# A change to a kernel

A Trainium2 kernel in raw Bass. Each change is traced through the code before it is run; then its result is given, and at the end why.

## The inputs

From the reference program:

~~~python
D_MODEL = 1024
BATCH = 1
SEQ = 512
DEPTH = 1
CHUNK = 64
EPS = 1e-6
FFN_DIM = 2816
GLA_HEADS = 4
GLA_DK = D_MODEL // 2
GLA_DV = D_MODEL
GLA_HK = GLA_DK // GLA_HEADS
GLA_HV = GLA_DV // GLA_HEADS
GLA_GK_RANK = 16
GLA_GATE_NORM = 16.0
SSM_D_INNER = 2 * D_MODEL
SSM_HEADDIM = 64
SSM_HEADS = SSM_D_INNER // SSM_HEADDIM
SSM_GROUPS = 8
SSM_HPG = SSM_HEADS // SSM_GROUPS
SSM_DSTATE = 128
SSM_CONV = 4
SSM_CONV_DIM = SSM_D_INNER + 2 * SSM_GROUPS * SSM_DSTATE
ATT_HEADS = 16
ATT_HD = D_MODEL // ATT_HEADS
ATT_W = ATT_HEADS * ATT_HD
ATT_LEFT_CHUNKS = 8
ATT_MAX_REL = 256
N_BRANCH = 3
IN_SIZES = (GLA_DK, GLA_DK, GLA_DV, GLA_DV, GLA_GK_RANK, SSM_D_INNER, SSM_CONV_DIM, SSM_HEADS, ATT_W, ATT_W, ATT_W, N_BRANCH * D_MODEL)
N_IN = sum(IN_SIZES)
kernel_name = 'hybrid_gla_ssd_chunkattn_macaron'
F32 = jnp.float32
~~~

The reference program's inputs, by name, type and shape:

~~~text
x: float32 [1, 512, 1024]
ffn1_norm: float32 [1, 1024]
ffn1_w_gate: float32 [1, 1024, 2816]
ffn1_w_up: float32 [1, 1024, 2816]
ffn1_w_down: float32 [1, 2816, 1024]
mix_norm: float32 [1, 1024]
w_in: float32 [1, 1024, 15408]
gla_w_gk: float32 [1, 16, 512]
gla_b_gk: float32 [1, 512]
gla_norm: float32 [1, 256]
ssm_conv_w: float32 [1, 4, 4096]
ssm_conv_b: float32 [1, 4096]
ssm_dt_bias: float32 [1, 32]
ssm_A_log: float32 [1, 32]
ssm_D: float32 [1, 32]
ssm_norm: float32 [1, 2048]
attn_rel_bias: float32 [1, 513, 16]
gate_bias: float32 [1, 3072]
w_branch_gla: float32 [1, 1024, 1024]
w_branch_ssm: float32 [1, 2048, 1024]
w_branch_attn: float32 [1, 1024, 1024]
w_out: float32 [1, 1024, 1024]
ffn2_norm: float32 [1, 1024]
ffn2_w_gate: float32 [1, 1024, 2816]
ffn2_w_up: float32 [1, 1024, 2816]
ffn2_w_down: float32 [1, 2816, 1024]
final_norm: float32 [1024]
~~~

## The kernel

This version passes the check below. Parts that the changes do not touch are left out, as marked.

~~~python
from contextlib import ExitStack
import numpy as np
import concourse.bass as bass
from concourse import mybir
F32 = mybir.dt.float32
F32R = mybir.dt.float32r
ALU = mybir.AluOpType
ACT = mybir.ActivationFunctionType
P = 128
T = 512
D = 1024
KT = D // P
FFN = 2816
FT = FFN // P
TT = T // P
# ... lines 16 to 18 left out
NG = 8
HPG = 4
HS = NG * HPG
# ... lines 22 to 35 left out
N_MERGE1 = N_SSM + 6 * NG
# ... lines 37 to 45 left out
W_MERGE1 = W_SSM + 6 * NG
# ... lines 47 to 52 left out
C_ALOG = C_GRP + 6 * NG
# ... lines 54 to 75 left out
ROUND = {
    "scalar": {
        "conv_begun": 4, "conv_tanh": 4, "x_copied": 1, "b_copied": 1, "decay_exp": 1, "z_tanh": 2,
        "ssm_squares": 4, "ssm_scaled_act": 2, "ssm_hi": 2,
        "gla_exp": 1, "gla_kt_copied": 1, "gla_r_tanh": 2, "gla_squares": 4, "gla_hi": 2,
        "att_qk_hi": 4, "att_p": 4, "att_pt_a": 4, "att_hi": 2,
# ... lines 82 to 93 stand in the diff
        "gla_a_done": 1, "gla_kt_turned": 1, "gla_u_done": 2, "gla_o_done": 1, "gla_turned": 1,
        "att_s": 2, "att_s_mid": 2, "att_turned": 4, "att_pv": 2,
    },
}
PER = {name: k for sems in ROUND.values() for name, k in sems.items()}
def after(name, r, j=0):
    return PER[name] * (r + 1) + j + 1
def last(name, r):
    return PER[name] * (r + 1) + PER[name] if not isinstance(r, int) or r >= 0 else PER[name]
def build(nc, a, out):
    ctx = ExitStack()
    with ctx:
        def sb(name, shape, dt=F32, stack=None):
            return (stack or ctx).enter_context(nc.sbuf_tensor(name, shape, dt))
        h = sb("h", [P, KT, T])
        r = ExitStack()
        UH = sb("UH", [P, KT, T], F32R, r)
        UL = sb("UL", [P, KT, T], F32R, r)
        r.close()
        r = ExitStack()
        GH = sb("GH", [P, KT, T], F32R, r)
# ... lines 115 to 122 stand in the diff
        WH01 = sb("WH01", [P, 2 * SLAB + TM_LATER], F32R)
        causal = sb("causal", [P, CH])
        half_gate_bias = sb("half_gate_bias", [P, 3 * KT])
        sb("gap0", [P, 112 - CH - 3 * KT])
# ... lines 127 to 143 left out
        late = ExitStack()
# ... lines 145 to 149 left out
        late.close()
# ... lines 151 to 153 left out
        early = ExitStack()
# ... lines 155 to 159 left out
        early.close()
        early = ExitStack()
        sb("first_gate", [P, T], F32, early)
        cum_rows = sb("cum_rows", [P, 2 * T], F32, early)
        early.close()
# ... lines 165 to 167 left out
        r = ExitStack()
        acc = sb("acc", [P, T], F32, r)
        sq = sb("sq", [P, 4, T], F32, r)
        HH = sb("HH", [P, FT, T], F32R, r)
        HL = sb("HL", [P, FT, T], F32R, r)
        hid = sb("hid", [P, RING, T], F32, r)
        r.close()
        NH = sb("NH", [P, KT, T], F32R)
        NL = sb("NL", [P, KT, T], F32R)
        r = ExitStack()
        w = ExitStack()
        SU = sb("SU", [P, 2 * NG, T], F32, w)
        w.close()
        SL = sb("SL", [P, 2 * NG, T], F32R, r)
        w = ExitStack()
        XT = sb("XT", [P, 2, T], F32, w)
        BT = sb("BT", [P, T], F32, w)
# ... lines 185 to 188 left out
        prep = ExitStack()
        dtv = sb("dtv", [P, T], F32, prep)
        dtw = sb("dtw", [P, 6, P], F32, prep)
        prep.close()
        XDT = sb("XDT", [P, TT, 256], F32, w)
        XTE = sb("XTE", [P, TT, 256], F32, w)
        prep = ExitStack()
        un = sb("un", [P, KT, T], F32, prep)
        prep.close()
        XD = sb("XD", [P, TT, 256], F32, w)
        BK = sb("BK", [P, TT, P], F32, w)
        prep = ExitStack()
        cum_turned = sb("cum_turned", [P, P], F32, prep)
        prep.close()
# ... lines 203 to 206 left out
        Y = sb("Y", [P, TT, 256], F32, w)
# ... lines 208 to 211 left out
        w.close()
        r.close()
        r = ExitStack()
        w = ExitStack()
# ... lines 216 to 225 left out
        w.close()
# ... lines 227 to 229 left out
        w = ExitStack()
# ... lines 231 to 239 left out
        w.close()
        w = ExitStack()
# ... lines 242 to 248 left out
        w.close()
        w = ExitStack()
        MH = sb("MH", [P, KT, T], F32R, w)
        ML = sb("ML", [P, KT, T], F32R, w)
        w.close()
        r.close()
# ... lines 255 to 257 left out
        I34 = ctx.enter_context(nc.psum_tensor("I34", [P, 2 * T], F32))
        kept_rows = nc.dram_tensor("kept_rows", (2, TT * HS, CH), F32, kind="Internal").ap()
        sems = {}
        def sem(name):
            sems[name] = ctx.enter_context(nc.semaphore(name))
            return sems[name]
        slab_landed = [sem(f"slab_landed{s}") for s in range(RING)]
        split_hi, split_lo, slab_done = sem("split_hi"), sem("split_lo"), sem("slab_done")
        g_free = [sem(f"g_free{s}") for s in range(3)]
        gate_scaled, gate_ready, gate_rms, hid_ready, hh_ready, hl_ready = (
            sem("gate_scaled"), sem("gate_ready"), sem("gate_rms"), sem("hid_ready"), sem("hh_ready"), sem("hl_ready"))
        h_updated, squared, acc_updated = sem("h_updated"), sem("squared"), sem("acc_updated")
        acc_clear = sem("acc_clear")
        norm_sums, norm_var, norm_rstd, norm_bc = (
            sem("norm_sums"), sem("norm_var"), sem("norm_rstd"), sem("norm_bc"))
        ut_ready, uh_ready, ul_ready = sem("ut_ready"), sem("uh_ready"), sem("ul_ready")
        rms_ready, raw_taps, z_scaled, z_gated = (
            sem("rms_ready"), sem("raw_taps"), sem("z_scaled"), sem("z_gated"))
        x_landed = [sem(f"x_landed{m}") for m in range(KT)]
        first_landed, first_hi, first_lo, second_hi = (
# ... lines 278 to 284 stand in the diff
        dt_act, dt_dve, dt_pe = sem("dt_act"), sem("dt_dve"), sem("dt_pe")
        rows_turned, rows_copied, rows_kept, rows_landed, decay_bounded = (
            sem("rows_turned"), sem("rows_copied"), sem("rows_kept"), sem("rows_landed"), sem("decay_bounded"))
        gk_act, gk_dve, gk_pe, gk_pool = sem("gk_act"), sem("gk_dve"), sem("gk_pe"), sem("gk_pool")
        bias_landed = [sem(f"bias_landed{s}") for s in range(2)]
        bias_masked = sem("bias_masked")
        taps = sem("taps")
        for group in ROUND.values():
            for name in group:
                sem(name)
        def inc(ins, name):
            return ins.then_inc(sems[name], 1)
        HID0, GATE0, RES0 = 2, 1, 2
        def token_major(n):
            for base, rounds, places in ((N_SSM, NG, (4, 5)), (N_GLA, HG, (1, 2, 4, 5)), (N_ATT, NQ, (4, 5))):
# ... lines 300 to 305 left out
        def update(c):
            bank, k = c % 2, c // 2 % 2
            return (I01, I34)[c // 4][:, bank * T + k * 256:bank * T + (k + 1) * 256]
# ... lines 309 to 315 left out
        def head_psum(e, col, width):
            if col < 2 * T:
                return (I01, I34)[e][:, col:col + width]
# ... lines 319 to 321 left out
        def _(sp):
            slabs = a["slabs"]
            def load(n):
                sp.dma_start(RAW[:, n.slot:n.slot + 1, :],
                             slabs[bass.ds(n.value, 1)].rearrange("s p c -> p s c")
                             ).then_inc(slab_landed[n.slot], 16)
            sp.dma_start(cst[:, 0:C_CONV], a["cst"][:, 0:C_CONV]).then_inc(cst_landed, 16)
            cut = FIRST_PIECE * P
            sp.dma_start(RAW[:, 0, 0:cut], slabs[0, :, 0:cut]).then_inc(first_landed, 16)
            sp.dma_start(RAW[:, 0, cut:SLAB], slabs[0, :, cut:SLAB]).then_inc(slab_landed[0], 16)
            for m in range(X_BY_ACT, KT):
                sp.dma_start(h[:, m, :], a["x"][:, m, :]).then_inc(x_landed[m], 16)
            load(At(1))
            sp.wait_ge(x_landed[KT - 1], 16)
            load(At(2))
            sp.dma_start(cst[:, C_CONV:], a["cst"][:, C_CONV:]).then_inc(cst_rest, 16)
            sp.wait_ge(consts, N_CONSTS)
            for k in range(3):
                sp.dma_start(wgk_raw[32 * k:32 * k + 16, :], a["wgk"]).then_inc(wgk_landed, 16)
            def next_load(n):
                sp.wait_ge(split_lo, n.value - (RING - 1))
                load(n)
            def loads(begin, end):
# ... lines 345 to 347 left out
                with sp.Fori(whole, end // RING) as i:
                    for j in range(RING):
                        next_load(At(j, i, RING))
                for n in range(end // RING * RING, end):
# ... lines 352 to 361 stand in the diff
            next_load(At(ahead))
            move_y(0, (2, 3))
            with sp.Fori(0, NG - 2) as i:
# ... lines 365 to 369 left out
            loads(ahead + 6 * (NG - 2) + 1, N_SLABS)
            for m in range(0, KT, 2):
                sp.wait_ge(out_ready, m + 2)
                sp.dma_start(out[:, m:m + 2, HALVES[0]], h[:, m:m + 2, HALVES[0]]).then_inc(stored, 16)
            for m in range(1, KT, 2):
                sp.wait_ge(out_ready, KT + m + 1)
                sp.dma_start(out[:, m, HALVES[1]], h[:, m, HALVES[1]]).then_inc(stored, 16)
        @block.gpsimd
        def _(pool):
# ... lines 379 to 403 left out
                pool.wait_ge(norm_var, 4 + half_no)
                cols = slice(2 * half_no, 2 * half_no + 2)
                nc.gpsimd.tensor_tensor(rstd4[:, cols], var4[:, cols], minus_half[:, cols], ALU.pow).then_inc(norm_rstd, 1)
# ... lines 407 to 412 stand in the diff
                pool.wait_ge(sems["ssm_scaled_act"], last("ssm_scaled_act", g - 1))
                inc(nc.gpsimd.tensor_tensor(var4[:, 0:TT], ss4[:], four_eps[:], ALU.add), "ssm_var")
                pool.wait_ge(sems["ssm_var"], after("ssm_var", g))
                inc(nc.gpsimd.tensor_tensor(rstd4[:, 0:TT], var4[:, 0:TT], minus_half[:, 0:TT], ALU.pow), "ssm_rstd")
            def gla(hd):
                pool.wait_ge(sems["gla_var"], after("gla_var", hd))
                inc(nc.gpsimd.tensor_tensor(rstd4[:, 0:TT], var4[:, 0:TT], minus_half[:, 0:TT], ALU.pow), "gla_rstd")
            def ffn(f):
# ... lines 421 to 424 left out
                with pool.Fori(0, FT // 3) as i:
# ... lines 426 to 430 left out
            pool.wait_ge(wgk_split, 1)
            nc.gpsimd.tensor_tensor(WGK[32:64, :], wgk_raw[32:64, :], WGK[32:64, :].bitcast(F32),
                                    ALU.subtract).then_inc(wgk_split, 1)
# ... lines 434 to 443 stand in the diff
            for hd in range(HG - 1):
                gla(hd)
            k_last = At(W_GLA + 6 * (HG - 1) + 3)
# ... lines 447 to 455 left out
        def _(pe):
# ... lines 457 to 659 left out
            def ssm_turn(g):
                pe.wait_ge(sems["conv_done"], last("conv_done", g))
                pe.wait_ge(sems["ssm_y"], last("ssm_y", g - 1))
# ... lines 663 to 670 left out
            def ssm_cb_u(g):
# ... lines 672 to 683 left out
                pe.wait_ge(sems["ssm_y"], after("ssm_y", g - 1, 0))
# ... lines 685 to 695 left out
            def ssm_inter(g):
                pe.wait_ge(sems["ssm_chain"], last("ssm_chain", g))
                for c in range(NCH):
                    if c == NCH - 2:
                        pe.wait_ge(sems["m_ready"], after("m_ready", g))
# ... lines 701 to 730 left out
            def output_half(n, wn, half_no, thirds=range(3)):
# ... lines 732 to 735 left out
                ins = blocks(G[:, wn.slot, :], n, half_no * KT, half_no * KT + KT, SH, SL, half_no == 0,
# ... lines 737 to 769 left out
            def ssm_turn_back(g):
                turn_back(Y, I34, ("ssm_scaled", "ssm_scaled_act"), g, "ssm_turned")
# ... lines 772 to 774 left out
            with pe.Fori(1, NG - 1) as i:
# ... lines 776 to 778 left out
            g = NG - 1
# ... lines 780 to 782 left out
            pe.wait_ge(sems["ssm_lo"], last("ssm_lo", 3))
# ... lines 784 to 789 left out
            output_half(n + 3, wn + 3, 0)
            need_slab(n + 4)
            pe.wait_ge(sems["ssm_lo"], last("ssm_lo", NG - 2))
            output_part(n + 4, wn + 1, KT, 2 * KT - 2, SH, SL, False, False)
# ... lines 794 to 800 stand in the diff
                dst = (I01[:, 0:T], I01[:, T:], I34[:, 0:T], I34[:, T:])[hd]
                ins = mm(dst, WGK[:, hd * P:(hd + 1) * P], LR[:], start=True, stop=True)
            ins.then_inc(gk_pe, 1)
            output_part(n + 4, wn + 1, 2 * KT - 2, 2 * KT, SH, SL, False, True, KT - 2)
            output_part(n + 5, wn + 3, 2 * KT - 2, 2 * KT, SH, SL, False, True, KT - 2)
            with pe.Fori(0, 2) as i:
# ... lines 807 to 811 left out
            def gla_a(hd):
# ... lines 813 to 819 left out
                for j in range(TT):
                    ins = nc.tensor.transpose(I34[:, j * P:(j + 1) * P], KT_[:, j * P:(j + 1) * P], ident[:])
# ... lines 822 to 851 left out
            for hd in range(HG - 1):
                project(At(N_GLA + 6 * (hd + 1)), At(W_GLA + 6 * (hd + 1)), GLA_KINDS, {
                    0: lambda: gla_a(hd), 1: lambda: gla_u(hd), 4: lambda: gla_o(hd),
                    8: lambda: turn_back(GO, I34, ("gla_o_ready",), hd, "gla_turned")})
# ... lines 856 to 960 left out
        def _(act):
# ... lines 962 to 968 left out
            A = nc.scalar.activation
# ... lines 970 to 976 left out
            def raw_hi(m, stage):
# ... lines 978 to 982 left out
                A(UH[:, bass.ds(m, 1), :].rearrange("p a t -> p (a t)"), h[:, bass.ds(m, 1), :].rearrange("p a t -> p (a t)"),
                  ACT.Copy, scale=cst[:, bass.ds((C_N1, C_NM, C_N2)[k] + m, 1)]).then_inc(uh_ready, 1)
            def square(m, k, slot, wait=True):
# ... lines 986 to 990 left out
                A(sq[:, slot, :], h[:, bass.ds(m, 1), :].rearrange("p a t -> p (a t)"), ACT.Square).then_inc(squared, 1)
# ... lines 992 to 996 left out
            def ffn(f):
# ... lines 998 to 1000 left out
                def tile(ft, n, t, weights=True):
# ... lines 1002 to 1004 left out
                    A(hid[:, t, :], hid[:, t, :], ACT.Silu).then_inc(gate_ready, 1)
# ... lines 1006 to 1021 left out
                def down(m, n, t):
# ... lines 1023 to 1032 left out
                    if f and isinstance(m, int) and m == KT - 1:
                        act.wait_ge(acc_updated, 8 * 3 + m + 1)
                        for half_no in range(2):
                            act.wait_ge(h_updated, RES0 + 16 + KT + half_no)
                            cols = HALVES[half_no]
                            A(sq[:, t, cols], h[:, m, cols], ACT.Square).then_inc(squared, 1)
# ... lines 1039 to 1045 left out
            def dt_exp():
                act.wait_ge(cst_rest, 16)
                act.wait_ge(dt_dve, DT_ABS)
                A(dtw[:, 2, :], dtw[:, 1, :], ACT.Exp, scale=-1.0).then_inc(dt_act, 1)
                A(minus_a[:], cst[:, C_ALOG:C_ALOG + HS], ACT.Exp).then_inc(dt_act, 1)
# ... lines 1051 to 1062 left out
            def decays_bound(g):
                act.wait_ge(sems["seg_ready"], after("seg_ready", g))
                A(M[:], M[:], ACT.Relu, scale=-1.0).then_inc(decay_bounded, 1)
# ... lines 1066 to 1068 left out
            def decay_exps():
                act.wait_ge(dt_pe, 2)
                flat = SC[:].rearrange("p r h -> p (r h)")
                nc.scalar.copy(flat[:, 24 * HS:28 * HS], I34[:, 0:128]).then_inc(dt_act, 1)
                A(flat[:, 12 * HS:16 * HS], I34[:, 0:128], ACT.Exp).then_inc(dt_act, 1)
                A(flat[:, 8 * HS:12 * HS], I34[:, 128:256], ACT.Exp).then_inc(dt_act, 1)
                for odd, src in enumerate((I34[:, 256:384], I34[:, T:T + 128])):
                    A(SC[:, 16 + odd:24:2, :], src.rearrange("p (c h) -> p c h", h=HS), ACT.Exp).then_inc(dt_act, 1)
            def conv_begin(p, t, n, wn, weights=True):
# ... lines 1078 to 1083 left out
                act.wait_ge(sems["conv_done"], after("conv_done", p, t - 2))
# ... lines 1085 to 1104 left out
            def z_tanh(p, n, wn):
                act.wait_ge(slab_done, n.value + 2)
                act.wait_ge(sems["conv_done"], last("conv_done", p))
# ... lines 1108 to 1110 left out
            def ssm_copy_exp(g, n=None):
                act.wait_ge(sems["xb_turned"], after("xb_turned", g))
                act.wait_ge(sems["ssm_y"], last("ssm_y", g - 1))
                act.wait_ge(sems["group_norm"], after("group_norm", g))
                for rr in range(HPG):
                    ins = A(XD[:, :, rr * CH:(rr + 1) * CH],
                            I01[:].rearrange("p (j c) -> p j c", j=TT)[:, :, rr * CH:(rr + 1) * CH], ACT.Copy,
                            scale=ggrp[:, 2 + rr:3 + rr])
# ... lines 1119 to 1123 left out
            def squares(src, dump, dst, name, g, scale=1.0):
                for j in range(TT):
                    act.wait_ge(sems[name], after(name, g, j - 1))
                    inc(A(dump[:], src(j), ACT.Square, scale=scale, accum_out=dst[:, j:j + 1]), name)
            def ssm_squares(g):
                act.wait_ge(sems["ssm_y"], last("ssm_y", g))
                act.wait_ge(sems["ssm_chain"], last("ssm_chain", g))
                squares(lambda j: Y[:, j, :], ssm_dump, ss4, "ssm_squares", g, 1.0 / 16)
            def ssm_scale(g):
                act.wait_ge(sems["ssm_rstd"], last("ssm_rstd", g))
                for j in range(TT // 2):
                    inc(A(Y[:, j, :], Y[:, j, :], ACT.Copy, scale=rstd4[:, j:j + 1]), "ssm_scaled_act")
            def evict_hi(src, dstH, k0, scale, turned, g, name):
                act.wait_ge(sems[turned], last(turned, g))
                for f in range(2):
                    inc(A(dstH[:, bass.ds(k0 + f, 1), :].rearrange("p a t -> p (a t)"), src[:, f * T:(f + 1) * T],
                          ACT.Copy, scale=scale[f]), name)
            ssm_norm_cols = [ggrp[:, f:f + 1] for f in range(2)]
            gla_norm_cols = [cst[:, C_GN + f:C_GN + f + 1] for f in range(2)]
            def gate_tanh(wn, slot, n, col):
                act.wait_ge(slab_done, n.value + 1)
                A(gate_th[:, slot, :], G[:, wn.slot, :], ACT.Tanh, bias=half_gate_bias[:, bass.ds(col, 1)],
                  scale=0.5).then_inc(g_free[wn.slot], 1)
# ... lines 1147 to 1176 left out
            def ssm_first():
# ... lines 1178 to 1193 left out
                rows_load(0)
                raw_z(n + 4, wn + 4)
                conv_begin(1, 0, n + 6, wn + 6, False)
                ssm_copy_exp(0, n + 8)
                for s in range(2):
                    act.wait_ge(z_scaled, 2 * s + 2)
                    inc(A(Y[:, 2 * s:2 * s + 2, :], ZS[:, 2 * s:2 * s + 2, :], ACT.Tanh, scale=0.5), "z_tanh")
            def ssm_hi(g):
# ... lines 1202 to 1210 stand in the diff
                for f in range(2):
                    inc(A(SH[:, 2 * NG - 2 + f, :], I34[:, f * T:(f + 1) * T], ACT.Copy, scale=ssm_norm_cols[f]), "ssm_hi")
            def ssm_round(p, n, wn, inner, not_last=True):
                first = isinstance(p, int) and p == 1
                for t in range(4):
                    if first and t == 0:
                        hi(n + 3)
                    else:
                        conv_begin(p, t, n + t, wn + t, t > 0)
                    if t == 0 and not first:
                        ssm_copy_exp(inner, n + 3)
                    if first and t == 1:
# ... lines 1223 to 1231 stand in the diff
                decays_bound(p)
                if not_last:
                    rows_load(p + 1)
                z_tanh(p, n + 4, wn + 4)
# ... lines 1236 to 1239 left out
            with act.Fori(0, NG - 3) as i:
                ssm_round(i + 2, At(N_SSM + 12, i, 6), At(W_SSM + 12, i, 6), i + 1)
            ssm_round(NG - 1, At(N_SSM + 6 * (NG - 1)), At(W_SSM + 6 * (NG - 1)), NG - 2, False)
            g = NG - 1
            n, wn = At(N_MERGE1), At(W_MERGE1)
            gate_tanh(wn, 0, n, KT)
            hi(n + 3)
# ... lines 1247 to 1254 stand in the diff
            for s in (6, 7, 8):
                hi(n + s)
            act.preload_act_table_set("natural_log_exp_and_others")
            for hd in range(HG):
                act.wait_ge(gk_dve, 2 * (hd + 1))
                A(EX[:, hd, :], EX[:, hd, :], ACT.Exp, scale=-1.0).then_inc(gk_act, 1)
                act.wait_ge(gk_act, 2 * hd + 1)
                A(EX[:, hd, :], EX[:, hd, :], ACT.Ln, bias=1.0).then_inc(gk_act, 1)
# ... lines 1263 to 1271 left out
            def gla_exps(p):
                act.wait_ge(sems["gla_t"], last("gla_t", p))
                A(EX[:, 0, :], TB[:, 0, :], ACT.Exp, scale=1 / GATE_NORM)
                A(EX[:, 1, :], TB[:, 0, :], ACT.Exp, scale=-1 / GATE_NORM)
                A(EX[:, 2, :], BB[:, p, :], ACT.Exp, scale=1 / GATE_NORM)
                A(EX[:, 3, :], TB[:, 1, :], ACT.Exp, scale=1 / GATE_NORM)
                act.wait_ge(sems["gla_chain"], last("gla_chain", p - 1))
                b_last = BB[:, p, :].rearrange("p (c t) -> p c t", t=CH)[:, :, CH - 1]
                inc(A(EL[:], b_last, ACT.Exp, scale=1 / GATE_NORM), "gla_exp")
            def gla_proj(p, n, wn, inner):
# ... lines 1282 to 1285 left out
                if inner is not None:
                    act.wait_ge(sems["gla_kt_turned"], after("gla_kt_turned", inner))
                    inc(nc.scalar.copy(KK[:].rearrange("p j c -> p (j c)"), I34[:, 0:T]), "gla_kt_copied")
# ... lines 1289 to 1296 left out
                if inner is not None:
                    gla_squares(inner)
# ... lines 1299 to 1301 left out
                for s in range(2):
                    inc(A(GTH[:, s, :], G[:, (wn + 4 + s).slot, :], ACT.Tanh, scale=0.5), "gla_r_tanh")
                hi(n + 7)
                hi(n + 8)
                if inner is not None:
                    evict_hi(I34, GH, 2 * inner, gla_norm_cols, "gla_turned", inner, "gla_hi")
# ... lines 1308 to 1320 left out
            def att_out(q, t, n, wn):
# ... lines 1322 to 1324 left out
                inc(A((AQH, AKH)[kind][:, f, :], G[:, (wn + t).slot, :], ACT.Copy, scale=(ATT_SCALE, 1.0)[kind]),
# ... lines 1326 to 1365 left out
            def merge2_part(nt, kind, n, wn, ahead=True):
# ... lines 1367 to 1370 left out
                if kind == 3:
                    act.wait_ge(m_final, nt + 1)
                    A(MH[:, bass.ds(nt, 1), :].rearrange("p a t -> p (a t)"),
                      merged[:, bass.ds(nt, 1), :].rearrange("p a t -> p (a t)"), ACT.Copy,
                      scale=0.5).then_inc(mh_ready, 1)
# ... lines 1376 to 1418 left out
        def _(dve):
# ... lines 1420 to 1426 left out
            def tile_of(ap, k):
                return ap[:, bass.ds(k, 1), :].rearrange("p a t -> p (a t)")
            def lo(n):
# ... lines 1430 to 1432 left out
                V.tensor_tensor(slab(WL, n), RAW[:, n.slot, :], slab(WH, n).bitcast(F32),
                                ALU.subtract).then_inc(split_lo, 1)
# ... lines 1435 to 1441 left out
            def raw_lo(m, stage):
                dve.wait_ge(uh_ready, 8 * stage + m + 1)
                col = (C_N1, C_NM, None, C_N2)[stage]
                V.scalar_tensor_tensor(tile_of(UL, m), tile_of(h, m), cst[:, bass.ds(col + m, 1)],
                                       tile_of(UH, m).bitcast(F32), ALU.mult, ALU.subtract).then_inc(ul_ready, 1)
# ... lines 1447 to 1449 left out
            def take_rms(k):
                dve.wait_ge(norm_bc, k + 1)
                V.tensor_copy(rms[:], I34[:, 0:T]).then_inc(rms_ready, 1)
# ... lines 1453 to 1476 left out
            def ffn(f):
                n0, nd = (N_FFN1, N_DOWN1) if f == 0 else (N_FFN2, N_DOWN2)
                def tile(ft, n, t):
                    first = isinstance(ft, int) and ft == 0
# ... lines 1481 to 1499 left out
                    V.tensor_tensor(tile_of(HL, ft), hid[:, t, :], tile_of(HH, ft).bitcast(F32),
                                    ALU.subtract).then_inc(hl_ready, 1)
# ... lines 1502 to 1579 left out
            def norm_mixer():
# ... lines 1581 to 1583 left out
                def scaled_lo(m):
                    dve.wait_ge(uh_ready, 16 + m + 1)
                    V.tensor_tensor(NL[:, m, :], un[:, m, :], NH[:, m, :].bitcast(F32),
                                    ALU.subtract).then_inc(ul_ready, 1)
# ... lines 1588 to 1617 left out
                V.tensor_tensor(LR[64:LR_ROWS, :], dtv[64:LR_ROWS, :], LR[64:LR_ROWS, :].bitcast(F32),
                                ALU.subtract).then_inc(lr_ready, 1)
                for m in range(4, KT):
                    scaled_lo(m)
            def conv_consts(p):
                dve.wait_ge(sems["conv_begun"], last("conv_begun", p - 1))
                inc(V.tensor_scalar(gconv[:, 0:20], cst[:, bass.ds(C_CONV + 20 * p, 20)], 0.5, None, ALU.mult), "conv_const")
                dve.wait_ge(sems["conv_const"], after("conv_const", p))
            def group_scalars(g):
                inc(V.tensor_copy(gsc[:], SC[:, 0:24, bass.ds(HPG * g, HPG)]), "group_const")
                dve.wait_ge(sems["group_const"], after("group_const", g))
            def decay_logs(g):
                dve.wait_ge(rows_landed, 32 * (g + 1))
                dve.wait_ge(sems["intra_done"], last("intra_done", g - 1))
                inc(V.tensor_tensor(M[:], cum_rows[:].rearrange("p (j r t) -> p j r t", j=TT, t=CH),
                                    bc(SC[:, 24:28, bass.ds(HPG * g, HPG)], CH), ALU.subtract), "seg_ready")
            def group_norm(g):
                dve.wait_ge(sems["x_copied"], last("x_copied", g - 1))
                inc(V.tensor_copy(ggrp[:, 2:6], cst[:, bass.ds(C_GRP + 6 * g + 2, 4)]), "group_norm")
            def group_gain(g):
# ... lines 1638 to 1660 stand in the diff
            def conv_taps(p, t, n, wn, taps_back=(1, 2, 3)):
                raw = isinstance(p, int) and p == 0
                cv, src = CV[:, t % 2, :], raw_x(t) if raw else G[:, wn.slot, :]
                dve.wait_ge(sems["conv_begun"], after("conv_begun", p, t))
# ... lines 1665 to 1674 left out
            def conv_silu(p, t):
# ... lines 1676 to 1682 left out
                inc(V.scalar_tensor_tensor(dst, TH[:, t % 2, :], 1.0, CV[:, t % 2, :], ALU.add, ALU.mult), "conv_done")
# ... lines 1684 to 1704 left out
            def ssm_m(g):
                dve.wait_ge(sems["cb_masked"], after("cb_masked", g))
                dve.wait_ge(sems["decay_exp"], after("decay_exp", g))
                inc(V.tensor_tensor(M[:], M[:], CBM[:].unsqueeze(2).to_broadcast([P, TT, HPG, CH]), ALU.mult),
                    "m_ready")
            def ssm_chain(g):
# ... lines 1711 to 1713 left out
                for c in range(7):
                    u = update(c)
                    dve.wait_ge(sems["u_done"], after("u_done", g, 0 if c < 4 else 1))
                    if c == 0:
                        inc(V.tensor_copy(SS[:, 1, :], u), "ssm_chain")
                        k += 1
                    else:
                        dve.wait_ge(sems["ssm_chain"], after("ssm_chain", g, k - 1))
                        inc(V.tensor_tensor(heads(ST[:]), heads(SS[:, c, :]), bc(gsc[:, 16 + c, :], CH), ALU.mult),
                            "ssm_chain")
                        k += 1
                        dve.wait_ge(sems["ssm_chain"], after("ssm_chain", g, k - 1))
                        inc(V.tensor_tensor(SS[:, c + 1, :], ST[:], u, ALU.add), "ssm_chain")
                        k += 1
                assert k == PER["ssm_chain"]
            def ssm_y(g):
                dve.wait_ge(sems["inter_done"], after("inter_done", g))
                if not isinstance(g, int) or g > 0:
                    dve.wait_ge(y_blocks, g)
                yf = Y[:].rearrange("p j c -> p (j c)")
                inc(V.tensor_tensor(heads(yf), heads(I34[:]), rows(3), ALU.mult), "ssm_y")
                dve.wait_ge(sems["ssm_y"], after("ssm_y", g, 0))
                dve.wait_ge(sems["intra_done"], after("intra_done", g))
                inc(V.tensor_tensor(yf, yf, I01[:], ALU.add), "ssm_y")
                dve.wait_ge(sems["ssm_y"], after("ssm_y", g, 1))
                dve.wait_ge(sems["x_copied"], after("x_copied", g))
                inc(V.tensor_tensor(yf, yf, XD[:].rearrange("p j c -> p (j c)"), ALU.add), "ssm_y")
                dve.wait_ge(sems["ssm_y"], after("ssm_y", g, 2))
                inc(V.tensor_tensor(yf, yf, ZS[:].rearrange("p j c -> p (j c)"), ALU.mult), "ssm_y")
            def ssm_scale(g):
                dve.wait_ge(sems["ssm_rstd"], last("ssm_rstd", g))
                for j in range(TT // 2, TT):
                    inc(V.tensor_scalar(Y[:, j, :], Y[:, j, :], rstd4[:, j:j + 1], None, ALU.mult), "ssm_scaled")
            def evict_lo(src, dH, dL, k0, scale, hi_name, g, name):
                for f in range(2):
                    dve.wait_ge(sems[hi_name], after(hi_name, g, f))
                    inc(V.scalar_tensor_tensor(tile_of(dL, k0 + f), src[:, f * T:(f + 1) * T], scale[f],
                                               tile_of(dH, k0 + f).bitcast(F32), ALU.mult, ALU.subtract), name)
# ... lines 1752 to 1757 left out
            def merge2_part(nt, kind, n, wn, gate_wn):
# ... lines 1759 to 1765 left out
                if kind == 3:
                    dve.wait_ge(mh_ready, nt + 1)
                    V.scalar_tensor_tensor(tile_of(ML, nt), tile_of(merged, nt), 0.5, tile_of(MH, nt).bitcast(F32),
                                           ALU.mult, ALU.subtract).then_inc(ml_ready, 1)
# ... lines 1770 to 1780 left out
            V.tensor_tensor(slab(WL, At(0))[:, 0:cut], RAW[:, 0, 0:cut], slab(WH, At(0))[:, 0:cut].bitcast(F32),
                            ALU.subtract).then_inc(first_lo, 1)
            raw_lo(1, 0)
            dve.wait_ge(split_hi, 1)
            V.tensor_tensor(slab(WL, At(0))[:, cut:SLAB], RAW[:, 0, cut:SLAB], slab(WH, At(0))[:, cut:SLAB].bitcast(F32),
                            ALU.subtract).then_inc(split_lo, 1)
# ... lines 1787 to 1798 left out
            def ssm_first():
# ... lines 1800 to 1807 left out
                group_gain(0)
# ... lines 1809 to 1814 left out
            def first_z():
                for s in range(2):
                    z = ZS[:, 2 * s:2 * s + 2, :]
                    dve.wait_ge(sems["z_tanh"], after("z_tanh", 0, s))
                    V.scalar_tensor_tensor(z, Y[:, 2 * s:2 * s + 2, :], 1.0, z, ALU.add, ALU.mult).then_inc(z_gated, 1)
                dve.wait_ge(z_gated, 2)
            def ssm_round(p, n, wn, inner):
                first = isinstance(p, int)
                if not first:
                    conv_consts(p)
                    group_norm(inner)
                for t in range(4):
                    if t == 2 and first:
                        lo(n + 5)
                    if t == 1 and first:
                        ssm_cb(inner)
                        ssm_chain(inner)
                    if t or not first:
                        conv_taps(p, t, n + t, wn + t)
                    if t == 1 and first:
                        ssm_m(inner)
                    if t == 0 and not first:
                        ssm_x(inner)
                    if t != 2 or not first:
                        lo(n + t + 3)
                    if t == 1 and not first:
                        ssm_cb(inner)
                        ssm_chain(inner)
                        ssm_m(inner)
                    if t == 2 and first:
                        first_z()
                        ssm_y(inner)
                    conv_silu(p, t)
                    if t == 0 and first:
                        decay_logs(0)
                    if t == 2 and not first:
                        ssm_y(inner)
                if first:
                    ssm_scale(inner)
                decay_logs(p)
                if not first:
                    ssm_scale(inner)
                turn_y(inner)
                z_silu(p, wn + 4)
                lo(n + 7)
# ... lines 1860 to 1866 stand in the diff
            ssm_first()
            ssm_round(1, At(N_SSM + 6), At(W_SSM + 6), 0)
            with dve.Fori(0, NG - 2) as i:
# ... lines 1870 to 1872 left out
            g = NG - 1
# ... lines 1874 to 1877 left out
            ssm_cb(g)
            ssm_chain(g)
            ssm_m(g)
# ... lines 1881 to 1887 stand in the diff
            lo(n + 6)
            take_output(wn + 1, wn, n + 4, 0, 0)
            lo(n + 7)
# ... lines 1891 to 1893 left out
            for hd in range(HG):
                src = (I01[:, 0:T], I01[:, T:], I34[:, 0:T], I34[:, T:])[hd]
# ... lines 1896 to 1909 left out
            for hd in range(HG):
                dve.wait_ge(gk_act, 2 * hd + 2)
                V.scalar_tensor_tensor(TB[:, hd % 2, :], BB[:, hd, :], 0.0, EX[:, hd, :], ALU.min,
                                       ALU.subtract).then_inc(gk_dve, 1)
# ... lines 1914 to 1921 left out
            def gla_proj(p, n, wn, inner):
                dve.wait_ge(sems["gla_exp"], last("gla_exp", p - 1))
                b3 = chunks(BB[:, p, :])
                inc(V.tensor_tensor(chunks(TB[:, 0, :]), b3, bc(b3[:, :, CH // 2], CH), ALU.subtract), "gla_t")
                inc(V.tensor_tensor(chunks(TB[:, 1, :]), bc(b3[:, :, CH - 1], CH), b3, ALU.subtract), "gla_t")
                lo(n + 3)
                if inner is not None:
                    gla_a_chain(inner)
# ... lines 1930 to 1937 left out
                if inner is not None:
                    gla_out(inner)
# ... lines 1940 to 1952 left out
                if inner is not None:
                    evict_lo(I34, GH, GL, 2 * inner, gla_norm_cols, "gla_hi", inner, "gla_lo")
# ... lines 1955 to 1965 left out
            def gla_out(hd):
                dve.wait_ge(sems["gla_squares"], last("gla_squares", hd))
                inc(V.tensor_scalar(var4[:, 0:TT], gss4[:], 4.0 / 256, 4 * EPS, ALU.mult, ALU.add), "gla_var")
                dve.wait_ge(sems["gla_rstd"], last("gla_rstd", hd))
# ... lines 1970 to 1975 left out
            def att_score(q, f, e):
# ... lines 1977 to 1981 left out
                for i in (3, 2, 0, 1):
                    o, wd = P_OFF[i], (i + 1) * P
                    inc(V.tensor_tensor_reduce(out=PR[:, e, o:o + wd], in0=head_psum(e, o, wd), in1=bias[:, e, T - wd:T],
                                               scale=1.0, scalar=-3.0e38, op0=ALU.add, op1=ALU.max,
# ... lines 1986 to 2007 left out
            def att_qk_lo(q, t):
# ... lines 2009 to 2012 left out
                V.scalar_tensor_tensor((AQL, AKL)[kind][:, f, :], G[:, wn.slot, :], (ATT_SCALE, 1.0)[kind],
                                       (AQH, AKH)[kind][:, f, :].bitcast(F32), ALU.mult,
                                       ALU.subtract).then_inc(g_free[wn.slot], 1)
# ... lines 2016 to 2074 left out
def score_order():
    starts = []
    for e, tiles in enumerate(((3, 2, 1, 0), (1, 3, 2, 0))):
        at = 0
# ... lines 2079 to 2082 left out
    return tuple((e, i, which) for at, e, i, which in sorted(starts, key=lambda s: s[:2]))
# ... lines 2084 to 2099 left out
    return np.concatenate(parts, axis=1).reshape(-1, P, SLAB)
# ... lines 2101 to 2106 left out
    for at in (0, 32, 64):
# ... lines 2108 to 2171 left out
~~~

## The check

Each version is built for the chip and then run in the instruction-level simulator with its race detector on. The run must end, and the outputs must be finite and agree with the reference within bounds. A version can fail by a data race, a semaphore race, a deadlock, NaN or inf, wrong values, a read of memory that it has not written, or a refusal by the build. The simulator fills memory that was never written with NaN and refuses most reads of bytes that still belong to an earlier tile.

## Change 1, to the kernel above

~~~diff
--- before.py
+++ after.py
@@ -82,12 +82,12 @@
     },
     "vector": {
         "conv_const": 1, "group_const": 1, "group_norm": 1, "group_gain": 1, "seg_ready": 1, "xdt_ready": 1, "xte_ready": 1, "cb_masked": 1,
-        "m_ready": 1, "conv_done": 4, "ssm_chain": 13, "ssm_y": 4, "ssm_scaled": 2, "ssm_lo": 2,
+        "m_ready": 1, "conv_done": 4, "ssm_chain": 13, "ssm_y": 4, "ssm_scaled": 2,
         "gla_t": 2, "gla_qh": 1, "gla_qt": 1, "gla_kh": 1, "gla_a_masked": 1, "gla_chain": 7, "gla_var": 1,
         "gla_o_ready": 4, "gla_lo": 2,
         "att_scored": 16, "att_neg": 4, "att_recip": 4, "att_scaled": 16, "att_pt_b": 6, "att_lo": 2,
     },
-    "gpsimd": {"ssm_var": 1, "ssm_rstd": 1, "gla_rstd": 1},
+    "gpsimd": {"ssm_lo": 2, "ssm_var": 1, "ssm_rstd": 1, "gla_rstd": 1},
     "tensor": {
         "xb_turned": 1, "cb_done": 1, "u_done": 2, "intra_done": 1, "inter_done": 1,
         "ssm_turned": 1,
@@ -115,8 +115,8 @@
         GL = sb("GL", [P, KT, T], F32R, r)
         r.close()
         r = ExitStack()
-        sb("y_turned_at", [P, 2 * NG - 4, T], F32, r)
-        y_turned = sb("y_turned", [P, 2 * TT, P], F32, r)
+        y_turned = sb("y_turned", [P, 4, 2 * TT, 32], F32, r)
+        y_rows = sb("y_rows", [P, 4, 2 * TT, 32], F32, r)
         r.close()
         SH = sb("SH", [P, 2 * NG, T], F32R)
         RAW = sb("RAW", [P, RING, SLAB])
@@ -278,7 +278,8 @@
             sem("first_landed"), sem("first_hi"), sem("first_lo"), sem("second_hi"))
         cst_landed, cst_rest, wgk_landed, wgk_split, lr_split = (
             sem("cst_landed"), sem("cst_rest"), sem("wgk_landed"), sem("wgk_split"), sem("lr_split"))
-        y_blocks, y_moved = sem("y_blocks"), sem("y_moved")
+        y_blocks, y_moved, y_scaled, ssm_lo_end = (
+            sem("y_blocks"), sem("y_moved"), sem("y_scaled"), sem("ssm_lo_end"))
         consts, half_bias, lr_ready = sem("consts"), sem("half_bias"), sem("lr_ready")
         m_sum, m_final, mh_ready, ml_ready = sem("m_sum"), sem("m_final"), sem("mh_ready"), sem("ml_ready")
         out_ready, stored, last_done = sem("out_ready"), sem("stored"), sem("last_done")
@@ -352,10 +353,11 @@
                     next_load(At(n))
             def move_y(g, parts):
                 sp.wait_ge(y_blocks, g + 1)
+                if parts[0] == 0 and (not isinstance(g, int) or g > 0):
+                    sp.wait_ge(y_scaled, 2 * g)
                 for b in parts:
                     for q in range(4):
-                        sp.dma_start(SU[32 * q:32 * q + 32, bass.ds(2 * g, 2), :].rearrange("p f (j c) -> p (f j) c", c=P)[:, :, 32 * b:32 * b + 32],
-                                     y_turned[32 * b:32 * b + 32, :, 32 * q:32 * q + 32]).then_inc(y_moved, 16)
+                        sp.dma_start(y_rows[32 * q:32 * q + 32, b], y_turned[32 * b:32 * b + 32, q]).then_inc(y_moved, 16)
             ahead = N_SSM + 16
             loads(RING, ahead)
             move_y(0, (0, 1))
@@ -407,6 +409,11 @@
             def norm(k):
                 pool.wait_ge(norm_var, k + 1)
                 nc.gpsimd.tensor_tensor(rstd4[:, 0:TT], var4[:, 0:TT], minus_half[:, 0:TT], ALU.pow).then_inc(norm_rstd, 1)
+            def ssm_lo(g):
+                pool.wait_ge(sems["ssm_hi"], last("ssm_hi", g))
+                pair = bass.ds(2 * g, 2)
+                ins = nc.gpsimd.tensor_tensor(SL[:, pair, :], SU[:, pair, :], SH[:, pair, :].bitcast(F32), ALU.subtract)
+                ins.then_inc(sems["ssm_lo"], 2)
             def ssm(g):
                 pool.wait_ge(sems["ssm_squares"], last("ssm_squares", g))
                 pool.wait_ge(sems["ssm_scaled"], last("ssm_scaled", g - 1))
@@ -434,10 +441,11 @@
             pool.wait_ge(wgk_split, 2)
             ffn(0)
             norm(1)
-            with pool.Fori(0, NG - 1) as i:
+            ssm(0)
+            with pool.Fori(1, NG) as i:
+                ssm_lo(i - 1)
                 ssm(i)
-            ssm(NG - 1)
-            pool.wait_ge(sems["ssm_lo"], last("ssm_lo", NG - 1))
+            pool.wait_ge(ssm_lo_end, 2)
             nc.gpsimd.memset(RM[:], 1.0).then_inc(gk_pool, 1)
             pool.wait_ge(gk_pool, 1)
             nc.gpsimd.memset(RM[:].rearrange("p (c t) -> p c t", t=CH)[:, :, 0:1], 0.0).then_inc(gk_pool, 1)
@@ -794,7 +802,7 @@
             ssm_turn_back(g)
             need_slab(n + 5)
             output_part(n + 5, wn + 3, KT, 2 * KT - 2, SH, SL, False, False)
-            pe.wait_ge(sems["ssm_lo"], last("ssm_lo", NG - 1))
+            pe.wait_ge(ssm_lo_end, 2)
             pe.wait_ge(lr_ready, 1)
             pe.wait_ge(wgk_split, 2)
             for hd in range(HG):
@@ -1202,9 +1210,12 @@
                 act.wait_ge(sems["group_gain"], after("group_gain", g))
                 act.wait_ge(y_moved, 256 * (g + 1))
                 for f in range(2):
-                    inc(A(SH[:, bass.ds(2 * g + f, 1), :].rearrange("p a t -> p (a t)"),
-                          SU[:, bass.ds(2 * g + f, 1), :].rearrange("p a t -> p (a t)"),
-                          ACT.Copy, scale=ssm_norm_cols[f]), "ssm_hi")
+                    A(SU[:, bass.ds(2 * g + f, 1), :].rearrange("p a (j b c) -> p (a j) b c", b=4, c=32),
+                      y_rows[:, :, TT * f:TT * f + TT, :].rearrange("p b j c -> p j b c"),
+                      ACT.Copy, scale=ssm_norm_cols[f]).then_inc(y_scaled, 1)
+                act.wait_ge(y_scaled, 2 * g + 2)
+                for f in range(2):
+                    inc(A(SH[:, bass.ds(2 * g + f, 1), :], SU[:, bass.ds(2 * g + f, 1), :], ACT.Copy), "ssm_hi")
             def ssm_hi_last():
                 act.wait_ge(sems["group_gain"], after("group_gain", NG - 1))
                 act.wait_ge(sems["ssm_turned"], last("ssm_turned", 0))
@@ -1223,9 +1234,9 @@
                         decays_bound(0)
                         rows_load(1)
                         decays(0)
+                    if t == 2 and not first:
+                        ssm_hi(inner - 1)
                     if t == 3:
-                        if not first:
-                            ssm_hi(inner - 1)
                         ssm_squares(inner)
                     conv_tanh(p, t, wn + t)
                 ssm_scale(inner)
@@ -1247,8 +1258,8 @@
             ssm_copy_exp(g)
             hi(n + 4)
             gate_tanh(wn + 2, 1, n + 2, KT + 1)
+            ssm_hi(g - 1)
             hi(n + 5)
-            ssm_hi(g - 1)
             ssm_squares(g)
             ssm_scale(g)
             ssm_hi_last()
@@ -1638,23 +1649,21 @@
                 dve.wait_ge(sems["ssm_hi"], last("ssm_hi", g - 1))
                 dve.wait_ge(sems["ssm_lo"], last("ssm_lo", g - 1))
                 inc(V.tensor_copy(ggrp[:, 0:2], cst[:, bass.ds(C_GRP + 6 * g, 2)]), "group_gain")
-            def ssm_lo(g):
-                dve.wait_ge(sems["group_gain"], after("group_gain", g))
-                dve.wait_ge(y_moved, 256 * (g + 1))
-                for f in range(2):
-                    dve.wait_ge(sems["ssm_hi"], after("ssm_hi", g, f))
-                    inc(V.scalar_tensor_tensor(tile_of(SL, 2 * g + f), tile_of(SU, 2 * g + f), ssm_norm_cols[f],
-                                               tile_of(SH, 2 * g + f).bitcast(F32), ALU.mult, ALU.subtract), "ssm_lo")
             def ssm_lo_last():
                 dve.wait_ge(sems["group_gain"], after("group_gain", NG - 1))
-                evict_lo(I34, SH, SL, 2 * NG - 2, ssm_norm_cols, "ssm_hi", NG - 1, "ssm_lo")
+                for f in range(2):
+                    dve.wait_ge(sems["ssm_hi"], after("ssm_hi", NG - 1, f))
+                    V.scalar_tensor_tensor(SL[:, 2 * NG - 2 + f, :], I34[:, f * T:(f + 1) * T], ssm_norm_cols[f],
+                                           SH[:, 2 * NG - 2 + f, :].bitcast(F32), ALU.mult,
+                                           ALU.subtract).then_inc(ssm_lo_end, 1)
             def turn_y(g):
                 dve.wait_ge(sems["ssm_scaled"], last("ssm_scaled", g))
                 dve.wait_ge(sems["ssm_scaled_act"], last("ssm_scaled_act", g))
                 if not isinstance(g, int) or g > 0:
                     dve.wait_ge(y_moved, 256 * g)
                 for f in range(2):
-                    ins = V.transpose(y_turned[:, TT * f:TT * f + TT, :], Y[:, :, f * P:(f + 1) * P])
+                    ins = V.transpose(y_turned[:, :, TT * f:TT * f + TT, :].rearrange("p q j c -> p j q c"),
+                                      Y[:, :, f * P:(f + 1) * P].rearrange("p j (q c) -> p j q c", c=32))
                 ins.then_inc(y_blocks, 1)
             taps_n = [0]
             taps_base = [0]
@@ -1860,7 +1869,6 @@
                 group_scalars(p)
                 lo(n + 8)
                 if not first:
-                    ssm_lo(inner - 1)
                     group_gain(inner)
             ssm_norm_cols = [ggrp[:, f:f + 1] for f in range(2)]
             gla_norm_cols = [cst[:, C_GN + f:C_GN + f + 1] for f in range(2)]
@@ -1881,7 +1889,6 @@
             lo(n + 4)
             ssm_y(g)
             lo(n + 5)
-            ssm_lo(g - 1)
             group_gain(g)
             ssm_scale(g)
             ssm_lo_last()
~~~

### Trace

1. The diff, in order.
- ROUND: `ssm_lo` moves from "vector" to "gpsimd", still 2 per round.
- Allocation: the 12-tile pad `y_turned_at` goes. `y_turned` becomes [P,4,8,32], and `y_rows` of the same size is new.
- Semaphores: `y_scaled` and `ssm_lo_end` are new.
- SP `move_y`: the destination is now `y_rows` instead of `SU`, with a new wait `y_scaled >= 2*g`.
- Pool: new `ssm_lo(g)`, run as `ssm_lo(i - 1)` before `ssm(i)`; the RM memset waits on `ssm_lo_end`.
- PE: the last `ssm_lo` wait becomes `ssm_lo_end >= 2`.
- ACT `ssm_hi`: y_rows to SU with scale, then SU to SH. It moves from t==3 to t==2, and ahead of `hi(n+5)` in the merge.
- DVE: `ssm_lo` removed, `ssm_lo_last` rewritten, `turn_y` writes a new layout.

2. Counts of `ssm_lo`. `last(name, r)` is 2*(r+1)+2, so every count carries one round of offset; the line that supplies it is left out. Pool runs i = 1..7, so groups 0..6 each add 2. After group 6 the value is 2+14 = 16, and `last("ssm_lo", NG - 2)` is 16. `last("ssm_lo", 3)` is 10, reached with group 3. Group 7 counts on `ssm_lo_end`, two instructions of 1 each. The counts agree.

3. `then_inc(sems["ssm_lo"], 2)` on a compute instruction: the Trainium skill's overview gives compute semaphores an increment of 1. Whether the builder refuses 2 is not printed, so some doubt stays here.

4. Do the moved pieces deadlock? In round p = 2 (inner = 1), ACT runs `ssm_hi(0)` at t==2. It needs `group_gain(0)` from DVE's `ssm_first` and y_moved 256. SP reaches 256 after `next_load(At(ahead))`, which depends on DVE work of round 1. Pool's `ssm_lo(0)` follows `ssm_hi(0)`, then `ssm(1)` takes `ssm_squares(1)`, which ACT issues at t==3. In the merge `ssm_hi(6)` needs y_moved 1792 and `group_gain(6)`; the latter is issued by DVE at the end of round 7. Neither printed dependency needs `hi(n+5)`. No cycle shows.

5. Is the rearrangement right? Old: SU[32q+r, f, 128j+32b+c] came from y_turned[32b+r, 4f+j, 32q+c]. New: y_rows[32q+r, b, 4f+j, c] comes from y_turned[32b+r, q, 4f+j, c], and ACT places it at j, b, c. The mapping is the same. Each AP has three free dims of sizes 4, 4, 32. Sixteen DMAs of 16 per group give 256, as waited for.

6. SU and SL share bytes, since SU's stack `w` closes before SL is taken. Pool's subtraction is elementwise in place over the identical range, after `ssm_hi` and so after both SU writes. All its operands are in SBUF, so GpSimd can take them. Nothing is wrong there.

7. Where do `y_turned` and `y_rows` lie now? UH+UL and GH+GL each fill 16 tiles of 512 words and are closed. Next `y_turned` and `y_rows` are taken on `r`, then `r.close()`, then `SH = sb("SH", [P, 2 * NG, T], F32R)`. SH therefore starts at the same base. Formerly 12 pad tiles put `y_turned` (1024 words, two tiles) over SH tiles 12 and 13, written only by `ssm_hi(6)` after the last move. Now `y_turned` covers words 0..1023, SH tiles 0 and 1; `y_rows` covers 1024..2047, SH tiles 2 and 3.

8. Run it. `ssm_hi(0)` in round 2 writes SH tiles 0, 1. At the end of round 2, `turn_y(1)` writes y_turned over those bytes. `ssm_hi(1)` in round 3 writes SH tiles 2, 3; then `move_y(2)` writes y_rows over them. This repeats through group 6. Nobody writes SH tiles 0..3 again, so `output_half`, which reads SH tiles 0..7 for half 0, takes raw y of group 6 in four of them. The values are finite and wrong.

9. Is the overwriting ordered against the readers? DVE's `turn_y(2)` follows `ssm_rstd(2)`, which Pool raises after `ssm_lo(1)`, so the early rounds are chained through Pool. For the last one, take the DMA of `move_y(6)` into y_rows, SH tiles 2 and 3. Its completion shows in `y_moved` reaching 1792. The printed waiter for that is ACT's `ssm_hi(6)`; the removed DVE `ssm_lo(g-1)` was another.

10. PE reads half 0 in `output_half(n + 3, wn + 3, 0)` after `ssm_lo >= last("ssm_lo", 3)` = 10, which group 3 meets. The wait for group 6 (`last("ssm_lo", NG - 2)`) stands only after `need_slab(n + 4)`. DVE's chain of group 7 gives PE the order after `turn_y(6)`, but `turn_y(6)` waits only y_moved 256*6. ACT's `hi(n+3)`, `ssm_copy_exp(g)` and `hi(n+4)` precede `ssm_hi(6)`, so they do not carry it either. PE waits for slabs that SP loads after these moves only from `need_slab(n + 4)` on, which stands behind this read. PE's lines 784 to 789 are left out, but no printed line closes this pair.

11. Remaining places. `ggrp[:, 0:2]` is rewritten only after ssm_hi and ssm_lo of the previous group. `y_rows` reuse waits `y_scaled >= 2*g`. RM waits ssm_lo_end, which follows `group_gain(7)` and hence `ssm_lo(6)`. PE's last blocks wait ssm_lo_end 2, covering SL tiles 14 and 15.

12. Weighing. The lost pad puts both staging buffers on live SH tiles, so wrong sums are certain if the run ends. Before any comparison, the detector should meet PE's read of SH tiles 2, 3 against the unawaited y_rows DMA of group 6. The forecast is a data race first, with wrong values as the runner-up.

Verdict before the run: it fails with a data race (chance of passing: 4 in 100).

### Result

The version read memory that it had not written, or went out of bounds.

~~~text
RuntimeError: Attempt to read data for sbuf tensor SH (id: 13) accessed memory that's potentially conflicting with
  - y_turned (line 107, 
~~~

## Trying a fix

Steps 7 and 8 found it: `y_turned` lies on `SH` tiles 0 and 1, the pair the cut message names. Its line 107 is the `return` in `sb`. Deleting `y_turned_at` did it; both buffers must move to tiles 12 to 15. The refused reader is likely PE.

~~~diff
--- before.py
+++ after.py
@@ -116,4 +116,5 @@
         r.close()
         r = ExitStack()
+        sb("y_turned_at", [P, 2 * NG - 4, T], F32, r)
         y_turned = sb("y_turned", [P, 4, 2 * TT, 32], F32, r)
         y_rows = sb("y_rows", [P, 4, 2 * TT, 32], F32, r)
~~~

Twelve pad tiles plus two per buffer total 16, exactly the size of `SH`, so no space is added. `ssm_hi(6)` writes tiles 12 and 13 after `y_moved` reaches 1792; `ssm_hi_last` writes 14 and 15 after `y_scaled` reaches 14. Both buffers are then dead. The increment of 2 and the new layouts are still unproved by a finished run, and an ordering fault in left-out lines may have been hidden, but passing is likely. Chance of passing: 88 in 100.

The patched version passed the check.

The run confirms the placement; the patched version was not run on a chip. The patch cures the fault and takes back only the deletion of the pad. "both buffers must move to tiles 12 to 15" is too strong: a place off the `SH` bytes would end this overlap too, though the printed lines do not show whether there is room for one. The message names no tile. That PE was the refused reader rests partly on left-out lines and stays a guess.

## Why change 1 failed

The check's rule decides: the simulator refuses most reads of bytes that still belong to an earlier tile. Where a tensor shares bytes with `SH`, each read of an `SH` tile must therefore find `SH`'s own write as the last one on those bytes.

Before the change the pad `sb("y_turned_at", [P, 2 * NG - 4, T], F32, r)` gave that protection: the staging buffer lay where `SH` is filled only after the last move.

A chip would be harmed: the code leaves raw y in SH tiles that the projection reads (not run).

The trace in hindsight. Steps 7 and 8 found the overlap correctly. The first slip is in step 8, which ends "The values are finite and wrong" without testing that read against the printed rule that most reads of an earlier tile's bytes are refused. Step 12 repeated it by ranking only a race and wrong values.

The range was printed: `output_half` takes SH blocks from `half_no * KT`, so tiles 0 and 1, under `y_turned`, likely come before tiles 2 and 3 (the body of `blocks` is left out). Step 10 itself gave the order after `turn_y(6)`, so a read of tile 0 there is ordered and meets foreign bytes. The unawaited `y_rows` DMA of steps 9 and 10 concerns tiles 2 and 3; the printed part of the message does not name it. The patched version lacks that pair: `y_rows` now lies over SH tiles 14 and 15, which `ssm_hi_last` fills after the moves and PE reads only after `ssm_lo_end`.

Step 3's doubt is also answered: the patched version keeps `ins.then_inc(sems["ssm_lo"], 2)`.

To carry over. When a change moves a buffer onto bytes of another tensor, by removing a pad or otherwise, list which tiles now share its bytes and whether each is written by its own tensor between the buffer's last write there and the tile's next read. Where an ordered read finds another tensor's bytes and comes before any unordered access, forecast this checker's ownership refusal, which covers most such reads, ahead of a possible race or wrong values.
